# A change to a kernel

A Trainium2 kernel in Tile. Each change is traced through the code before it is run; then its result is given, and at the end why.

## The inputs

From the reference program:

~~~python
D_MODEL = 1024
BATCH = 1
SEQ = 1024
DEPTH = 2
DEC_BATCH = 8
DEC_SEQ = 4
PAST_LEN = 8192
PAGE_SIZE = 128
N_EVEN = (DEPTH + 1) // 2
N_ODD = DEPTH // 2
A_WIDTH = D_MODEL // 2
A_GROUP = 16
A_GROUPS = A_WIDTH // A_GROUP
A_STATE = 64
S5_MIN_STEP = 1e-3
S5_MAX_STEP = 1e-1
B_WIDTH = D_MODEL // 2
B_EXPAND = 128
B_HEADS = B_WIDTH // B_EXPAND
B_KDIM = B_EXPAND
B_VDIM = B_WIDTH // B_HEADS
B_CHUNK = 16
EVEN_SPLITS = tuple(int(s) for s in np.cumsum([A_WIDTH, A_WIDTH, B_WIDTH, B_WIDTH, B_WIDTH]))
EVEN_IN = 2 * A_WIDTH + 4 * B_WIDTH
C_HEAD = 64
C_HEADS = D_MODEL // C_HEAD
C_DECAY_LORA = max(32, int(round(1.8 * D_MODEL ** 0.5 / 32)) * 32)
C_AAA_LORA = max(32, int(round(1.8 * D_MODEL ** 0.5 / 32)) * 32)
C_MV_LORA = max(32, int(round(1.3 * D_MODEL ** 0.5 / 32)) * 32)
C_GATE_LORA = max(32, int(round(0.6 * D_MODEL ** 0.8 / 32)) * 32)
C_VRES_LAYERS = max(N_ODD - 1, 0)
DECAY_SCALE = math.exp(-0.5)
RMS_EPS = 1e-6
GN_EPS = 64e-5
~~~

The reference program's inputs, by name, type and shape:

~~~text
x_prompt: float32 [1, 1024, 1024]
x_sample: float32 [8, 4, 1024]
state_ssm_re: float32 [1, 8, 32, 64]
state_ssm_im: float32 [1, 8, 32, 64]
state_hgrn: float32 [1, 8, 4, 128, 128]
state_wkv: float32 [1, 8, 16, 64, 64]
state_shift: float32 [1, 8, 1024]
norm_w: float32 [2, 1024]
final_norm_w: float32 [1024]
even_w_in: float32 [1, 1024, 3072]
even_w_out: float32 [1, 1024, 1024]
ssm_lambda_re: float32 [1, 32, 64]
ssm_lambda_im: float32 [1, 32, 64]
ssm_log_step: float32 [1, 32]
ssm_b_re: float32 [1, 32, 64, 16]
ssm_b_im: float32 [1, 32, 64, 16]
ssm_c_re: float32 [1, 32, 16, 64]
ssm_c_im: float32 [1, 32, 16, 64]
ssm_d: float32 [1, 32, 16]
ssm_glu_w: float32 [1, 512, 512]
ssm_glu_b: float32 [1, 512]
hgrn_lower_bounds: float32 [1, 512]
hgrn_norm_w: float32 [1, 128]
rw_mix: float32 [1, 6, 1024]
rw_w_rkvz: float32 [1, 4, 1024, 1024]
rw_w0: float32 [1, 1024]
rw_w1: float32 [1, 1024, 64]
rw_w2: float32 [1, 64, 1024]
rw_a0: float32 [1, 1024]
rw_a1: float32 [1, 1024, 64]
rw_a2: float32 [1, 64, 1024]
rw_v0: float32 [0, 1024]
rw_v1: float32 [0, 1024, 32]
rw_v2: float32 [0, 32, 1024]
rw_g1: float32 [1, 1024, 160]
rw_g2: float32 [1, 160, 1024]
rw_k_k: float32 [1, 1024]
rw_k_a: float32 [1, 1024]
rw_r_k: float32 [1, 16, 64]
rw_ln_w: float32 [1, 1024]
rw_ln_b: float32 [1, 1024]
rw_w_o: float32 [1, 1024, 1024]
~~~

## The kernel

This version passes the check below. Parts that the changes do not touch are left out, as marked.

~~~python
# ... lines 1 to 5 stand in the diff
from concourse.masks import make_identity
F32 = mybir.dt.float32
F32R = mybir.dt.float32r
U32 = mybir.dt.uint32
I32 = mybir.dt.int32
AF = mybir.ActivationFunctionType
ALU = mybir.AluOpType
PSUM = bass.MemoryType.PSUM
D = 1024
SEQ = 1024
NB, NS = 8, 4
NT = SEQ + NB * NS
KT = D // 128
CH = 352
NCH = 3
UN = 2
HALF = ((0, 512, ((0, 512),)), (512, 544, ((0, 272), (272, 272))))
# ... lines 23 to 27 left out
class Builder:
    def __init__(self, tc, I, O, dbg=None):
        self.tc, self.nc, self.I, self.O = tc, tc.nc, I, O
# ... lines 31 to 33 left out
        self.stagger, self.lead, self.rate, self.rate1 = 4, 4, 1.3, 2.0
# ... lines 35 to 39 left out
    def dump(self, name, src, idx=None):
        if name in self.dbg:
            dst = self.dbg[name]
            if idx is not None:
                dst = dst[idx]
            self.nc.sync.dma_start(dst, src)
# ... lines 46 to 50 left out
    def dma2(self, out, in_):
        self.nc.scalar.dma_start(out, in_)
# ... lines 53 to 78 left out
    def rstd_rows(self, ss, n):
        nc = self.nc
        nc.scalar.activation(ss, ss, AF.Sqrt, bias=self.eps[:n], scale=1.0 / D)
        nc.vector.reciprocal(out=ss, in_=ss)
    def bcast_cols(self, out, rs, n):
        nc = self.nc
        dg = self.sm.tile([128, 128], F32, tag="dg", name="dg", bufs=1)
        nc.vector.tensor_scalar(out=dg[:n, :n], in0=self.ident[:n, :n], scalar1=rs, scalar2=None, op0=ALU.mult)
        ps = self.pq.tile([128, 128], F32, tag="xs", name="bc", bufs=3)
        nc.tensor.matmul(ps[:, :n], self.ones[:n, :], dg[:n, :n], start=True, stop=True)
        self.evac(out, ps[:, :n], n)
    def load_x(self, xp, hf, keep):
        nc, I, V = self.nc, self.I, self.nc.vector
        c0, n, cuts = HALF[hf]
        rbc = self.rbc[hf]
        xt = []
        for i in ((4,) if hf else ()) + tuple(range(4)):
# ... lines 96 to 100 left out
            for f in range(2):
                nc.scalar.activation(self.evt("sq")[:q, 0:512], t[:q, 512 * f:512 * f + 512], AF.Square,
# ... lines 103 to 106 left out
            if i < 4:
                xt.append(t)
# ... lines 109 to 115 left out
        for k in range(KT):
            x = self.xx.tile([128, 554], F32, tag="xn", name="x", bufs=8)
            ps = self.bank()
# ... lines 119 to 124 left out
            xs.append(self.normed(hf, k, x))
        return xs
    def normed(self, hf, k, x):
        n = HALF[hf][1]
        y = self.evt("xn")
# ... lines 130 to 134 left out
    def reload_x(self, hf):
        c0, n, cuts = HALF[hf]
        xs = []
        for k in range(KT):
            x = self.xx.tile([128, 554], F32, tag="xn", name="x", bufs=8)
            self.dma2(x[:, :n], self.xT_d[k][:, c0:c0 + n])
            xs.append(self.normed(hf, k, x))
        return xs
    def proj_in(self, hf, xs, order):
        nc = self.nc
        W = self.I["even_w_in"][0]
        c0, n, cuts = HALF[hf]
        for m in order:
            w = self.weights2(W[:, 128 * m:128 * m + 128], KT)
            ev = self.evt()
            kind = m // 4
            def out(ps, q0, q):
                if kind in (1, 2, 5):
                    self.load["act"] += 400
                    nc.scalar.activation(ev[:, q0:q0 + q], ps, AF.Silu)
                else:
                    self.evac(ev[:, q0:q0 + q], ps, q)
            self.dense2([(w, xs)], cuts, out)
            if kind == 0:
                self.spill_u(hf, m, ev)
            else:
                self.dma2(self.pr_d[m][:, c0:c0 + n], ev[:, :n])
            self.dump("proj", ev[:, :n], (m, slice(0, 128), slice(c0, c0 + n)))
# ... lines 163 to 165 left out
    def spill_u(self, hf, m, ev):
        G = self.nc.gpsimd
        us = self.keep.tile([128, 8, 80], F32, tag="us", name="us", bufs=2)
        G.tensor_copy(us[:, :, 0:64], ev[:, 0:512].rearrange("p (c s) -> p s c", s=8))
        if hf:
            sam = ev[:, 512:544].rearrange("p (b t) -> p t b", t=NS)
# ... lines 172 to 177 left out
    def s5_params(self, keep, sp):
        nc, I = self.nc, self.I
        T = lambda name, *sh: sp.tile([128, *sh], F32, name=name)
# ... lines 181 to 194 left out
        V, G = nc.vector, nc.gpsimd
        V.tensor_scalar(out=lr, in0=lr, scalar1=-1e-4, scalar2=None, op0=ALU.min)
        ls = T("ls", 32)
        self.dma(ls[:1], I["ssm_log_step"])
        ps = self.pq.tile([128, 32], F32, tag="xs", name="lps", bufs=3)
        nc.tensor.matmul(ps, self.ones[:1, :], ls[:1, :], start=True, stop=True)
        step, lrs, ang, rn, r = T("step", 32), T("lrs", 32), T("ang", 32), T("rn", 32), T("r", 32)
        en, er, ep, ek = T("en", 32), T("er", 32), T("ep", 32), sp.tile([128, 32], I32, name="ek")
# ... lines 203 to 221 left out
        V.tensor_copy(step, ps)
        exp(step, step)
        V.tensor_tensor(out=lrs, in0=lr, in1=step, op=ALU.mult)
        V.tensor_tensor(out=ang, in0=li, in1=step, op=ALU.mult)
# ... lines 226 to 228 left out
        V.tensor_scalar(out=lrs, in0=lrs, scalar1=8.0, scalar2=None, op0=ALU.mult)
# ... lines 230 to 233 left out
        V.tensor_scalar(out=r, in0=r, scalar1=3.1415925, scalar2=-3.1415925, op0=ALU.min, op1=ALU.max)
        sn, hs, cs = T("sn", 32), T("hs", 32), T("cs", 32)
        nc.scalar.activation(sn, r, AF.Sin)
        nc.scalar.activation(hs, r, AF.Sin, scale=0.5)
        V.tensor_tensor(out=cs, in0=hs, in1=hs, op=ALU.mult)
        V.tensor_scalar(out=cs, in0=cs, scalar1=-2.0, scalar2=1.0, op0=ALU.mult, op1=ALU.add)
        t1, t2 = T("t1", 32, 8), T("t2", 32, 8)
        def cmul(e, ore, oim, a, b, n=None):
            x, y = (t1[:, :, 0], t2[:, :, 0]) if n is None else (t1[:, :, :n], t2[:, :, :n])
# ... lines 243 to 250 left out
        pr, pi = T("pr", 32, 9), T("pi", 32, 9)
        V.memset(pr[:, :, 0], 1.0)
        V.memset(pi[:, :, 0], 0.0)
        V.tensor_tensor(out=pr[:, :, 1], in0=mag, in1=cs, op=ALU.mult)
        V.tensor_tensor(out=pi[:, :, 1], in0=mag, in1=sn, op=ALU.mult)
        k = 1
        while k < 8:
            top = [p[:, :, k:k + 1].broadcast_to([128, 32, k]) for p in (pr, pi)]
            cmul(V, pr[:, :, k + 1:2 * k + 1], pi[:, :, k + 1:2 * k + 1],
                 (pr[:, :, 1:k + 1], pi[:, :, 1:k + 1]), top, k)
            k *= 2
        den, nr, cr, ci = T("den", 32), T("nr", 32), T("cr", 32), T("ci", 32)
        V.tensor_tensor(out=den, in0=lr, in1=lr, op=ALU.mult)
        V.tensor_tensor(out=nr, in0=li, in1=li, op=ALU.mult)
        V.tensor_tensor(out=den, in0=den, in1=nr, op=ALU.add)
        V.reciprocal(out=den, in_=den)
        V.tensor_scalar(out=nr, in0=pr[:, :, 1], scalar1=1.0, scalar2=None, op0=ALU.subtract)
        nli = T("nli", 32)
        V.tensor_scalar(out=nli, in0=li, scalar1=-1.0, scalar2=None, op0=ALU.mult)
        cmul(V, cr, ci, (nr, pi[:, :, 1]), (lr, nli))
        V.tensor_tensor(out=cr, in0=cr, in1=den, op=ALU.mult)
        V.tensor_tensor(out=ci, in0=ci, in1=den, op=ALU.mult)
        rr, ri = T("rr", 32, 8), T("ri", 32, 8)
        for s in range(8):
            G.tensor_copy(rr[:, :, s], pr[:, :, 7 - s])
# ... lines 276 to 279 left out
        V.tensor_scalar(out=self.xi, in0=self.xi, scalar1=sgn, scalar2=-1.0, op0=ALU.mult, op1=ALU.mult)
        self.gr, self.gi = K("gr", 32, 9), K("gi", 32, 9)
        V.tensor_scalar(out=self.gr, in0=pr, scalar1=sgn, scalar2=None, op0=ALU.mult)
        V.tensor_scalar(out=self.gi, in0=pi, scalar1=-1.0, scalar2=None, op0=ALU.mult)
        self.a4r, self.a4i = K("a4r", 32), K("a4i", 32)
        V.tensor_copy(self.a4r, pr[:, :, 4])
        V.tensor_scalar(out=self.a4i, in0=pi[:, :, 4], scalar1=sgn, scalar2=-1.0, op0=ALU.mult, op1=ALU.mult)
        V.tensor_scalar(out=sn, in0=sn, scalar1=sgn, scalar2=None, op0=ALU.mult)
        jr, ji = K("jr", 32, 16), K("ji", 32, 16)
        ir, ii = K("ir", 32, 8), K("ii", 32, 8)
        a = (cs, sn)
# ... lines 291 to 294 left out
        for tr, ti, n in ((jr, ji, 16), (ir, ii, 8)):
# ... lines 296 to 300 left out
            while 2 * k < n:
# ... lines 302 to 306 left out
            for h in range(0, n, 8):
                c, d = tr[:, :, h:h + 8], ti[:, :, h:h + 8]
                V.tensor_tensor(out=t1, in0=c, in1=c, op=ALU.mult)
                V.tensor_tensor(out=t2, in0=d, in1=d, op=ALU.mult)
                V.tensor_tensor(out=t1, in0=t1, in1=t2, op=ALU.add)
                V.tensor_scalar(out=t1, in0=t1, scalar1=-0.5, scalar2=1.5, op0=ALU.mult, op1=ALU.add)
                V.tensor_tensor(out=c, in0=c, in1=t1, op=ALU.mult)
                V.tensor_tensor(out=d, in0=d, in1=t1, op=ALU.mult)
# ... lines 315 to 331 left out
    def s5_part(self, sp, m, e):
        nc, I = self.nc, self.I
        V, G = nc.vector, nc.gpsimd
        g0 = 8 * m + 4 * e
        gs = slice(g0, g0 + 4)
        T = lambda name, *sh, bufs=1, dt=F32: sp.tile([128, *sh], dt, tag=name, name=name, bufs=bufs)
# ... lines 338 to 353 left out
        X, Gt, t1, t2 = T("X", 4, 8, 16), T("G", 4, 9, 16), T("ta", 4, 9, 16), T("tb", 4, 9, 16)
        for out, n, pa, pb, sa, sb in ((X, 8, self.xr, self.xi, bst, bsw), (Gt, 9, self.gr, self.gi, cst, csw)):
            for w, o, p, x in ((V, t1, pa, sa), (G, t2, pb, sb)):
                w.tensor_tensor(out=o[:, :, :n], in0=p[:, gs].unsqueeze(3).broadcast_to([128, 4, n, 16]),
                                in1=x[:].unsqueeze(2).broadcast_to([128, 4, n, 16]), op=ALU.mult)
            V.tensor_tensor(out=out, in0=t1[:, :, :n], in1=t2[:, :, :n], op=ALU.add)
        ET, ES = T("ET", 4, 128), T("ES", 4, 128)
        ps = PS(4, 128)
# ... lines 362 to 368 left out
        ps = PS(4, 128)
# ... lines 370 to 374 left out
        V.tensor_tensor(out=dd[:16], in0=self.ident[:16, :16].unsqueeze(1).broadcast_to([16, 4, 16]),
                        in1=self.dT[:16, gs].unsqueeze(2).broadcast_to([16, 4, 16]), op=ALU.mult)
        V.tensor_tensor(out=KK[:16, :, 0:16], in0=KK[:16, :, 0:16], in1=dd[:16], op=ALU.add)
# ... lines 378 to 408 left out
        V.tensor_tensor_scan(out=f2(Ht), data0=f2(dec), data1=f2(r1), initial=0.0, op0=ALU.mult, op1=ALU.add)
        m1, m2, ms = T("r1", 4, 128), T("r2", 4, 128), T("tb", 4, 128)
        G.tensor_tensor(out=m2, in0=Ht, in1=sinn, op=ALU.mult)
        V.tensor_tensor(out=m1, in0=Ht, in1=cosn, op=ALU.mult)
# ... lines 413 to 417 left out
        V.tensor_tensor(out=HP[:, :, 1:128], in0=m1[:, :, 0:127], in1=ms[:, :, 0:127], op=ALU.add)
        V.tensor_tensor(out=self.fin[:, gs].unsqueeze(2), in0=m1[:, :, 127:128], in1=ms[:, :, 127:128], op=ALU.add)
        sf, sg = self.sfin[:, :, gs], T("sg", NB, 4)
        bc = lambda t: t[:, gs].unsqueeze(1).broadcast_to([128, NB, 4])
        V.tensor_tensor(out=sf, in0=self.h0[:, :, gs], in1=bc(self.a4r), op=ALU.mult)
        V.tensor_tensor(out=sg, in0=self.h0s[:, :, gs], in1=bc(self.a4i), op=ALU.mult)
        V.tensor_tensor(out=sf, in0=sf, in1=sg, op=ALU.add)
        V.tensor_tensor(out=sf, in0=sf, in1=sinc[:].rearrange("p g b -> p b g"), op=ALU.add)
# ... lines 426 to 439 left out
        ps = self.pq.tile([128, 128], F32, tag="xs", name="fps", bufs=3)
# ... lines 441 to 453 left out
        nc, G, V = self.nc, self.nc.gpsimd, self.nc.vector
# ... lines 455 to 466 left out
        V.tensor_tensor(out=g[:32].rearrange("p (b t) -> p b t", t=NS),
                        in0=f[:32, 0:32].rearrange("p (b t) -> p b t", t=NS),
                        in1=self.bm[:32].unsqueeze(2).broadcast_to([32, NB, NS]), op=ALU.mult)
        self.cbl = K("cbl", 32, dt=U32)
        V.tensor_copy(self.cbl[:32], g[:32])
        self.rs = K("rs", 544)
# ... lines 473 to 482 left out
    def hgrn_head(self, sp, hf, h):
        nc, I, O = self.nc, self.I, self.O
        V, G, A = nc.vector, nc.gpsimd, nc.scalar
        c0, n, cuts = HALF[hf]
        T = lambda name, *sh, bufs=1, dt=F32: sp.tile([128, *sh], dt, tag=name, name=name, bufs=bufs)
# ... lines 488 to 497 left out
        A.activation(lf, lf, AF.Exp, scale=-1.0)
        A.activation(lf, lf, AF.Ln, bias=self.one)
        V.scalar_tensor_tensor(out=lf, in0=f, scalar=0.0, in1=lf, op0=ALU.min, op1=ALU.subtract)
        b = W("hb")
        V.tensor_tensor_scan(out=b, data0=self.rs[:, :n], data1=lf, initial=0.0, op0=ALU.mult, op1=ALU.add)
# ... lines 503 to 517 left out
        V.tensor_tensor(out=dl, in0=b3[:, :, 127:128], in1=b3[:, :, 111:112], op=ALU.subtract)
        V.tensor_copy(wq[:, 0], r4[:, 0])
        V.tensor_tensor(out=wq[:, 1:4], in0=r4[:, 1:4], in1=dl[:, 0:3].broadcast_to([128, 3, 4]), op=ALU.add)
# ... lines 521 to 527 left out
        V.tensor_tensor(out=v33(b), in0=v33(b), in1=rr.unsqueeze(2).broadcast_to([128, nr, 32]), op=ALU.subtract)
# ... lines 529 to 532 left out
        V.tensor_tensor(out=q, in0=q, in1=b, op=ALU.mult)
# ... lines 534 to 549 left out
        for dst, src, smp in pairs:
# ... lines 551 to 553 left out
            self.evac(dst[:, 0:4], ps, 512)
            if hf:
                ps = PS(128)
                nc.tensor.transpose(ps[:32], smp[:, 512:544] if smp is not None else ke[:].rearrange("p b t -> p (b t)"), self.ident)
                self.evac(dst[:32, 4], ps[:32], 128)
        yield
        att = self.att[h % 2]
        ps = PS(4, 128)
# ... lines 562 to 567 left out
        for i in range(4):
            m, cs = 32 * (i + 1), slice(32 * i, 32 * i + 32)
            V.copy_predicated(att[:m, :, cs], self.cau[:m, cs].unsqueeze(1).broadcast_to([m, 4, 32]), ps[:m, :, cs])
# ... lines 571 to 591 left out
        V.tensor_scalar(out=self.SH[h], in0=St, scalar1=dl[:, 3], scalar2=None, op0=ALU.mult)
        yield
        if hf:
# ... lines 595 to 597 left out
            for s in range(NB):
                cs = slice(512 + NS * s, 512 + NS * s + NS)
                nc.tensor.matmul(ps[:, NS * s:NS * s + NS], S0[:, s], q[:, cs], start=False, stop=s == NB - 1)
# ... lines 601 to 610 left out
        self.dump("o", o, (h, slice(0, 128), slice(c0, c0 + n)))
        sq, rst = W("hl"), W("hb")
        A.activation(sq, o, AF.Square)
        for q0, w in cuts:
            ps = PS(w)
            nc.tensor.matmul(ps, self.ones, sq[:, q0:q0 + w], start=True, stop=True)
            A.activation(rst[:, q0:q0 + w], ps, AF.Ln, scale=1.0 / 128, bias=self.eps)
        A.activation(rst, rst, AF.Exp, scale=-0.5)
        V.scalar_tensor_tensor(out=o, in0=o, scalar=self.hw, in1=rst, op0=ALU.mult, op1=ALU.mult)
# ... lines 620 to 623 left out
    def glu(self, hf, gp):
        nc, V, G = self.nc, self.nc.vector, self.nc.gpsimd
        c0, n, cuts = HALF[hf]
        q = n // 8 + (4 if hf else 0)
        ys = []
        for m in range(4):
            yl = gp.tile([128, 8, 72], F32, tag="yl", name="yl", bufs=2)
            self.dma2(yl[:, :, :q], self.y_d[m][:, :, 64 * hf:64 * hf + q])
# ... lines 632 to 635 left out
            ys.append(y)
# ... lines 637 to 639 left out
        for m in range(4):
            w = self.weights2(self.I["ssm_glu_w"][0, :, 128 * m:128 * m + 128], 4)
            za = gp.tile([128, 544], F32, tag="za", name="za", bufs=2)
            self.dma2(za[:, :n], self.pr_d[4 + m][:, c0:c0 + n])
            G.tensor_tensor(out=za[:, :n], in0=za[:, :n], in1=ys[m][:, :n], op=ALU.mult)
            ev = self.evt()
            self.dense2([(w, xs)], cuts, lambda ps, q0, w: nc.scalar.activation(
                ev[:, q0:q0 + w], ps, AF.Sigmoid, bias=self.glub[:, m:m + 1]))
            V.tensor_tensor(out=ev[:, :n], in0=ev[:, :n], in1=za[:, :n], op=ALU.mult)
            cat.append(self.cut(ev, n))
            yield
        self.cat = cat
    def proj_out(self, hf):
        nc, V = self.nc, self.nc.vector
        c0, n, cuts = HALF[hf]
        xs = list(self.cat)
        for h in range(4):
            t = self.evt("o")
            self.dma2(t[:, :n], self.cat_d[h][:, c0:c0 + n])
            xs.append(self.cut(t, n))
        yield
        for m in range(KT):
            w = self.weights2(self.I["even_w_out"][0, :, 128 * m:128 * m + 128], KT)
            if hf:
                r = self.evt("res")
            else:
                x = self.xx.tile([128, 554], F32, tag="xn", name="h1", bufs=8)
                self.xn.append(x)
                r = x[:, 1:545]
            self.dma2(r[:, :n], self.xT_d[m][:, c0:c0 + n])
            self.dense2([(w, xs)], cuts, lambda ps, q0, q: V.tensor_tensor(
                out=r[:, q0:q0 + q], in0=r[:, q0:q0 + q], in1=ps, op=ALU.add))
            self.dma2(self.h1_d[m][:, c0:c0 + n], r[:, :n])
            self.dump("h1", r[:, :n], (m, slice(0, 128), slice(c0, c0 + n)))
            yield
    def pools(self, st):
        P = lambda name, **kw: st.enter_context(self.tc.tile_pool(name=name, bufs=1, **kw))
        self.dp, self.wp, self.xx, self.ev = P("dps", space=PSUM), P("w"), P("x"), P("e")
# ... lines 678 to 682 left out
    def weights2(self, src, nk, m=128, name="w"):
        with self.tc.high_priority():
            wh = self.wp.tile([128, nk, m], F32R, tag="wh", name=f"{name}h", bufs=2)
            wl = self.wp.tile([128, nk, m], F32R, tag="wl", name=f"{name}l", bufs=2)
            for k in range(0, nk, 4):
                ws = self.wp.tile([128, 4, m], F32, tag="ws", name=f"{name}s", bufs=2)
                if isinstance(src, tuple):
                    for i, x in enumerate(src):
                        self.dma2(ws[64 * i:64 * i + 64], x[:, 128 * k:128 * k + 512].rearrange("p (k m) -> p k m", m=m))
                else:
                    self.dma2(ws, src.rearrange("(k p) m -> p k m", p=128)[:, k:k + 4])
                self.wcount += 1
                self.split(wh[:, k:k + 4], wl[:, k:k + 4], ws, lo_pool=self.wcount % 8 < self.wpool)
        return wh, wl
    def stage(self, tag, *sh, dt=F32):
        return self.prep.tile([128, *sh], dt, tag=tag, name=tag, bufs=2 if tag in ("ek", "es", "ea", "er") else 1)
    def bank(self):
        return self.dp.tile([128, 512], F32, tag="d", name="dps", bufs=self.banks["d"])
    def dense2(self, parts, cuts, out, m=128):
        terms = [(u, k, v) for (wh, wl), xs in parts for k, (a, b) in enumerate(xs) for u, v in ((wh, a), (wh, b), (wl, a))]
        for c0, n in cuts:
            p = self.bank()[:m, :n]
# ... lines 705 to 708 left out
    def norm1(self, hf, temp):
        nc, V, G, A = self.nc, self.nc.vector, self.nc.gpsimd, self.nc.scalar
        c0, n, cuts = HALF[hf]
        T = lambda tag, *sh, bufs=1: self.ev.tile([128, *sh], F32, tag=tag, name=tag, bufs=bufs)
        acc, rs = temp(), temp()
        if hf:
            hs = T("mt", 288, bufs=2)[:, 0:256].rearrange("p (k t) -> p k t", t=32)
            self.xn = []
            for k in range(KT):
# ... lines 718 to 720 left out
                self.xn.append(x)
# ... lines 722 to 730 left out
        for p0, q in cuts:
            ps = self.bank()
            nc.tensor.matmul(ps[:, :q], self.ones, acc[:, p0:p0 + q], start=True, stop=True)
            A.activation(rs[:, p0:p0 + q], ps[:, :q], AF.Sqrt, bias=self.eps, scale=1.0 / D)
        V.reciprocal(out=rs[:, :n], in_=rs[:, :n])
        for k, x in enumerate(self.xn):
            V.scalar_tensor_tensor(out=x[:, 1:513], in0=x[:, 1:513], scalar=self.nw1[:, k:k + 1], in1=rs[:, 0:512],
                                   op0=ALU.mult, op1=ALU.mult)
            if hf:
                smp = x[:, 513:553].rearrange("p (b t) -> p b t", t=NS + 1)
                s3 = lambda t: t.rearrange("p (b t) -> p b t", t=NS)
                V.scalar_tensor_tensor(out=smp[:, :, 1:5], in0=s3(hs[:, k]), scalar=self.nw1[:, k:k + 1],
                                       in1=s3(rs[:, 512:544]), op0=ALU.mult, op1=ALU.mult)
# ... lines 744 to 752 left out
        if hf:
            lo = self.stage("BK", KT, 128)
# ... lines 755 to 767 left out
    def l1_constants(self, kp):
        nc, V = self.nc, self.nc.vector
        K = lambda name, *sh: kp.tile([128, *sh], F32, name=name)
        sl = self.stage("BK", KT, 128)
        self.dma(sl[:8].rearrange("p k f -> p (k f)"), self.I["state_shift"][0])
        ps = self.PS(KT, NB)
# ... lines 774 to 787 left out
    def mixed(self, hf, m):
        V, A = self.nc.vector, self.nc.scalar
        c0, n, cuts = HALF[hf]
        xs = []
        with self.tc.high_priority():
            for k, x in enumerate(self.xn):
# ... lines 794 to 796 left out
                for p0 in (0, 256):
                    t, y = (self.ev.tile([128, 288], F32, tag=g, name=g, bufs=2) for g in ("mt", "mx"))
# ... lines 799 to 809 left out
                xs.append((xh, xl))
        return xs
    def lora_weights(self, names):
        with self.tc.high_priority():
            T = lambda tag: self.wp.tile([128, KT, 128], F32R, tag=tag, name=tag, bufs=2)
            plain, scaled = (T("wh"), T("wl")), (T("wh"), T("wl"))
            for k in range(0, KT, 4):
                ws, wm = (self.wp.tile([128, 4, 128], F32, tag="ws", name="ws", bufs=2) for i in range(2))
                for i, (nm, m) in enumerate(names):
                    cs = slice(64 * i, 64 * i + 64)
                    self.dma2(ws[:, :, cs], self.I[f"rw_{nm}1"][0].rearrange("(k p) m -> p k m", p=128)[:, k:k + 4])
                    j = m * KT + k
                    self.nc.gpsimd.tensor_tensor(out=wm[:, :, cs], in0=ws[:, :, cs], op=ALU.mult,
# ... lines 823 to 826 left out
    def plain(self, hf):
        V, A, G = self.nc.vector, self.nc.scalar, self.nc.gpsimd
        c0, n, cuts = HALF[hf]
        xs = []
        with self.tc.high_priority():
            for k, x in enumerate(self.xn):
# ... lines 833 to 839 left out
                xs.append((h, l))
        return xs
    def difference(self, hf):
        V, A, G = self.nc.vector, self.nc.scalar, self.nc.gpsimd
        c0, n, cuts = HALF[hf]
        xs = []
        with self.tc.high_priority():
            for k, x in enumerate(self.xn):
                h, l = self.pair(n)
                for p0 in (0, 256):
                    d = self.ev.tile([128, 288], F32, tag="mt", name="mt", bufs=2)
# ... lines 851 to 858 left out
                xs.append((h, l))
        return xs
    def second(self, t):
        src = self.I["rw_g2"][0, :, 128 * t:128 * t + 128]
        T = lambda tag, dt: self.gp.tile([128, 2, 128], dt, tag=tag, name=tag, bufs=1 if dt == F32 else 2)
        with self.tc.high_priority():
            ws, wh, wl = T("w2s", F32), T("w2h", F32R), T("w2l", F32R)
            self.dma2(ws[:, 0], src[0:128])
            self.dma2(ws[0:32, 1], src[128:160])
            self.split(wh[:, 0], wl[:, 0], ws[:, 0])
            self.split(wh[0:32, 1], wl[0:32, 1], ws[0:32, 1])
            self.evac(wh[32:64, 1], ws[0:32, 1], 128)
            self.evac(wh[64:96, 1], wl[0:32, 1].bitcast(F32), 128)
        return wh, wl
    def product(self, ps, w, x, c0, n, first, last):
        (wh, wl), (xh, xl) = w, x
        cs = slice(c0, c0 + n)
        self.nc.tensor.matmul(ps, wh, xh[:, cs], start=first, stop=False)
        self.nc.tensor.matmul(ps, wh, xl[:, cs], start=False, stop=False)
        self.nc.tensor.matmul(ps, wl, xh[:, cs], start=False, stop=last)
    def evt(self, name="ev"):
        return self.ev.tile([128, 544], F32, tag="ev", name=name, bufs=3)
    def l1_first(self, hf):
        nc, I, V, A = self.nc, self.I, self.nc.vector, self.nc.scalar
        c0, n, cuts = HALF[hf]
        cs = slice(c0, c0 + n)
        lo = self.evt("lora")
        parts = self.lora_weights((("w", 1), ("a", 4)))
        xs = self.plain(hf), self.difference(hf)
        def first(ps, q0, q):
            A.activation(lo[0:64, q0:q0 + q], ps[0:64], AF.Tanh)
            A.activation(lo[64:128, q0:q0 + q], ps[64:128], AF.Copy)
# ... lines 891 to 907 stand in the diff
                w = self.weights2(I["rw_w_rkvz"][0, j, :, 128 * t:128 * t + 128], KT)
                ev = self.evt()
                self.dense2([(w, xs)], cuts, lambda ps, q0, q: self.evac(ev[:, q0:q0 + q], ps, q))
# ... lines 911 to 926 stand in the diff
        xs = self.mixed(hf, 5)
        gs = []
        for r0, m in ((0, 128), (128, 32)):
            w = self.weights2(I["rw_g1"][0, :, r0:r0 + m], KT, m=m)
            t = self.evt("gl")[:, :n]
            self.dense2([(w, xs)], cuts, lambda ps, q0, q: A.activation(t[:m, q0:q0 + q], ps, AF.Sigmoid), m=m)
            if m == 128:
                h, l = (self.gp.tile([128, 544], F32R, tag=x, name=x, bufs=1)[:, :n] for x in ("gh", "gl"))
                with self.tc.high_priority():
                    self.split(h, l, t)
                gs.append((h, l))
# ... lines 938 to 943 left out
        for t in range(KT):
            ms = slice(128 * t, 128 * t + 128)
            w = self.weights2(I["rw_w_rkvz"][0, 3, :, ms], KT)
            ev = self.evt()
            self.dense2([(w, xs)], cuts, lambda ps, q0, q: A.activation(ev[:, q0:q0 + q], ps, AF.Silu))
            wh, wl = self.second(t)
            for q0, q in cuts:
                ps = self.bank()[:, :q]
                self.product(ps, (wh[:, 0], wl[:, 0]), gs[0], q0, q, True, False)
                nc.tensor.matmul(ps, wh[0:96, 1], g[0:96, q0:q0 + q], start=False, stop=True)
                V.tensor_tensor(out=ev[:, q0:q0 + q], in0=ev[:, q0:q0 + q], in1=ps, op=ALU.mult)
            self.dma2(self.g_d[t][:, c0:c0 + n], ev[:, :n])
            if hf:
                self.made["g"] += 1
            yield
    def rwkv_constants(self, kp):
        nc, G, V, I = self.nc, self.nc.gpsimd, self.nc.vector, self.I
# ... lines 961 to 970 left out
        V.tensor_scalar(out=self.omka, in0=vec["k_a"], scalar1=-1.0, scalar2=1.0, op0=ALU.mult, op1=ALU.add)
# ... lines 972 to 996 left out
        V.tensor_scalar(out=self.hkk, in0=vec["k_k"], scalar1=-0.5, scalar2=None, op0=ALU.mult)
# ... lines 998 to 1001 left out
        hs = self.stage("e2", 544)[:, 0:128]
        ps = self.PS(128)
# ... lines 1004 to 1012 left out
    def key_sums(self, hf, p, k):
        nc, V, A = self.nc, self.nc.vector, self.nc.scalar
        c0, n, cuts = HALF[hf]
        T = lambda tag, dt=F32: self.prep.tile([128, 544], dt, tag=tag, name=tag, bufs=1)
        if p % 4 == 0:
            self.ksum = T("ks")
            self.nc.gpsimd.memset(self.ksum[0:98, :n], 1.0)
        q4 = slice(32 * (p % 4), 32 * (p % 4) + 2)
        sq = T("e2")
        A.activation(sq[:, :n], k, AF.Square, scale=self.rwv["k_k"][:, p:p + 1])
        for q0, q in cuts:
            ps = self.PS(q)
            nc.tensor.matmul(ps[q4], self.hcol, sq[:, q0:q0 + q], start=True, stop=True)
            V.tensor_scalar(out=self.ksum[q4, q0:q0 + q], in0=ps[q4], scalar1=1e-24, scalar2=None, op0=ALU.max)
    def key_norms(self, hf):
# ... lines 1028 to 1034 stand in the diff
        V.tensor_tensor(out=z, in0=z, in1=x, op=ALU.mult)
        V.scalar_tensor_tensor(out=y, in0=z, scalar=-3.0, in1=y, op0=ALU.add, op1=ALU.mult)
        h, l = T("kh", F32R), T("kl", F32R)
        self.split(h, l, y)
        self.krst = h, l
    def rwkv_pre(self, hf, p):
        nc = self.nc
        V, G, A = nc.vector, nc.gpsimd, nc.scalar
        T = lambda name, *sh, bufs=1: self.prep.tile([128, *sh], F32, tag=name, name=name, bufs=bufs)
# ... lines 1044 to 1046 left out
        c0, n, cuts = HALF[hf]
        gs = slice(c0, c0 + n)
        k, sw, a, r = (T(x, 544, bufs=2)[:, :n] for x in ("ek", "es", "ea", "er"))
        for t, d in ((k, self.k_d), (sw, self.sw_d), (a, self.a_d), (r, self.r_d)):
            self.dma(t, d[p][:, gs])
        ZR, BK = T("ZR", 8, 2, 64), T("BK", 8, 2, 64)
        t1, t3 = (T(f"e{i}", 544)[:, :n] for i in range(2))
        q4 = slice(32 * (p % 4), 32 * (p % 4) + 2)
        for q0, q in cuts:
            cs = slice(q0, q0 + q)
            ps = self.PS(q)
            for i, y in enumerate(self.krst):
                nc.tensor.matmul(ps, self.hsel[q4], y[q4, cs], start=i == 0, stop=i == 1)
            V.scalar_tensor_tensor(out=t1[:, cs], in0=k[:, cs], scalar=c1(self.hkk), in1=ps, op0=ALU.mult, op1=ALU.mult)
        pr = lambda t: t[:, 0:512].rearrange("p (n c) -> p n c", c=64)
        sm3 = lambda t: t.rearrange("p (b t) -> p b t", t=NS)
        sm = lambda t: t[:, 512:544].rearrange("p (b t) -> p b t", t=NS)
        V.tensor_tensor_scan(out=t3, data0=self.rs1[:, :n], data1=sw, initial=0.0, op0=ALU.mult, op1=ALU.add)
        P = sw
        A.activation(P, t3, AF.Exp, scale=-CDEC)
        A.activation(t3, t3, AF.Exp, scale=CDEC)
        A.activation(PC[:, 8 * hf:8 * hf + 8].unsqueeze(2), pr(P)[:, :, 63:64], AF.Copy)
        if hf:
            A.activation(PC[:, 16:24].unsqueeze(2), sm(P)[:, :, NS - 1:NS], AF.Copy)
        def both(e, x, y, main, j):
            e.tensor_tensor(out=main, in0=pr(x), in1=pr(y), op=ALU.mult)
            if hf:
                e.tensor_tensor(out=SM[:, j], in0=x[:, 512:544], in1=y[:, 512:544], op=ALU.mult)
        for x, d, z in ((pr(t1), pr(P), ZR[:, :, 0]),) + (((sm(t1), sm(P), sm3(SM[:, 0])),) if hf else ()):
            c = x.shape[2]
            V.tensor_tensor(out=z[:, :, 1:c], in0=x[:, :, 1:c], in1=d[:, :, 0:c - 1], op=ALU.mult)
            G.tensor_copy(z[:, :, 0:1], x[:, :, 0:1])
        V.tensor_tensor(out=t1, in0=t1, in1=a, op=ALU.mult)
        both(V, t1, t3, BK[:, :, 0], 3)
        A.activation(a, a, AF.Identity, scale=c1(W["k_a"]), bias=c1(self.omka))
        V.tensor_tensor(out=k, in0=k, in1=a, op=ALU.mult)
        both(V, k, t3, BK[:, :, 1], 4)
        both(G, r, P, ZR[:, :, 1], 1)
        V.scalar_tensor_tensor(out=r, in0=r, scalar=c1(W["r_k"]), in1=k, op0=ALU.mult, op1=ALU.mult)
# ... lines 1086 to 1091 stand in the diff
                hr = slice(64 * h, 64 * h + 64)
                nc.tensor.matmul(ps[hr, c], BK[hr, c, 0], ZR[hr, c, 0], start=True, stop=True)
        Nt = pr(t1)
        V.tensor_tensor(out=Nt, in0=ps, in1=self.cm[:, 0].unsqueeze(1).broadcast_to([128, 8, 64]), op=ALU.mult)
        self.dma(self.n_d[hf][p], Nt)
    def rwkv_inverse(self, hf, b):
        V, G, A = self.nc.vector, self.nc.gpsimd, self.nc.scalar
        T = lambda name, *sh: self.prep.tile([128, *sh], F32, tag=name, name=name, bufs=1)
        N, X, tm = T("sN", 32, 32), T("sX", 32, 32), T("sT", 272)
        for p in range(4):
            for i in range(2):
                for h in range(2):
                    q = 32 * p + 16 * i + 8 * h
                    src = self.n_d[hf][4 * b + p][64 * h + 32 * i:64 * h + 32 * i + 32, :, 32 * i:32 * i + 32]
                    self.dma(N[q:q + 8], src.rearrange("s c t -> c s t"))
        G.memset(X, 0.0)
        G.memset(X[:].rearrange("p s t -> p (s t)")[:, 0:1024:33], 1.0)
        E = V if (hf, b) in self.sub_dve else G
        for j in range(31):
            n = 31 - j
            w = tm[:, 0:(j + 1) * n].rearrange("p (s t) -> p s t", t=n)
            E.tensor_tensor(out=w, in0=X[:, 0:j + 1, j:j + 1].broadcast_to([128, j + 1, n]),
                            in1=N[:, j, j + 1:32].unsqueeze(1).broadcast_to([128, j + 1, n]), op=ALU.mult)
            E.tensor_tensor(out=X[:, 0:j + 1, j + 1:32], in0=X[:, 0:j + 1, j + 1:32], in1=w, op=ALU.subtract)
        G.dma_start(self.x_d[hf][b], X)
        Xn = T("sN", 32, 32)
        A.activation(Xn, X[:].rearrange("q s t -> q t s"), AF.Copy)
        G.dma_start(self.xn_d[hf][b], Xn)
    def chains(self):
        so, lead = self.stagger, self.lead
        todo = [(hf, p) for hf in range(2) for p in range(KT)]
        st = [dict() for _ in todo]
        prep = [[self.rwkv_prep(hf, p, u, st[i]) for u in range(8 // UN)] for i, (hf, p) in enumerate(todo)]
        chain = [self.rwkv_chain(hf, p, st[i]) for i, (hf, p) in enumerate(todo)]
        tail = [self.rwkv_tail(hf, p, st[i]) for i, (hf, p) in enumerate(todo)]
        def advance(g, n=1000, ahead=0):
            with self.tc.high_priority(offset=ahead):
                for _ in range(n):
                    if next(g, self) is self:
# ... lines 1131 to 1137 stand in the diff
                c = slot - so * i
                if 0 <= c + lead < 8 and (c + lead) % UN == 0:
                    self.rwkv_load(hf, p, (c + lead) // UN, st[i])
            for i in range(N):
                c = slot - so * i
                if 0 <= c < 8:
                    advance(prep[i][c // UN], ahead=self.ahead[1])
                    advance(chain[i], 1, self.ahead[0])
# ... lines 1146 to 1157 left out
    def rwkv_load(self, hf, p, u, st):
        T = lambda name, *sh, bufs: self.ch.tile([128, *sh], F32, tag=name, name=name, bufs=bufs)
        c0, n, cuts = HALF[hf]
        cs = slice(8 * hf + UN * u, 8 * hf + UN * u + UN)
        ZR, BK, DT = T("ZR", UN, 2, 64, bufs=self.nzr), T("BK", UN, 2, 64, bufs=self.nbk), self.DT[self.unit % len(self.DT)]
        self.unit += 1
        self.dma(BK, self.bk_d[p][:, cs])
        self.dma(ZR, self.zr_d[p][:, cs])
# ... lines 1166 to 1172 left out
        q = lambda i, h: slice(32 * (p % 4) + 16 * i + 8 * h + UN * u, 32 * (p % 4) + 16 * i + 8 * h + UN * u + UN)
        DA = T("DA", 2, UN, 32, bufs=self.nbk)
# ... lines 1175 to 1180 left out
        st[u] = [ZR, BK, DT, DA, v]
    def rwkv_prep(self, hf, p, u, st):
        nc, pp = self.nc, self.pq
        V, G, A = nc.vector, nc.gpsimd, nc.scalar
        T = lambda name, *sh, bufs=1: self.ch.tile([128, *sh], F32, tag=name, name=name, bufs=bufs)
        PS = lambda *sh: self.PS(*sh, tag="m")
        f2 = lambda t: t.rearrange("p a s -> p (a s)")
        ZR, BK, DT, DA, v = st[u]
        M, BT, L = T("M", UN, 2, 2, 64, bufs=4), T("BT", UN, 128, bufs=4), T("L", UN, 128, bufs=4)
# ... lines 1190 to 1192 left out
        for c in range(UN):
            for h in range(2):
                hr = slice(64 * h, 64 * h + 64)
                nc.tensor.matmul(pm[h][:, c], f2(BK[hr, c]), f2(ZR[hr, c]), start=True, stop=True)
# ... lines 1197 to 1200 left out
        for c in range(UN):
            nc.tensor.transpose(pt[:, c], f2(BK[:, c]), self.ident)
# ... lines 1203 to 1228 left out
    def rwkv_chain(self, hf, p, st):
# ... lines 1230 to 1235 left out
        hrs = [slice(64 * h, 64 * h + 64) for h in range(2)]
        mm = nc.tensor.matmul
        for u in range(8 // UN):
            ZR, BK, DT, DA, v, M, BT, L = st[u]
            Ss = []
            for c in range(UN):
                cc = 8 * hf + UN * u + c
                Ss.append(S)
# ... lines 1244 to 1246 left out
                if S is not None:
                    for h in range(2):
                        mm(px[hrs[h], 0], ZR[hrs[h], c, 0], S[hrs[h]], start=False, stop=True)
# ... lines 1250 to 1268 left out
            for c in range(UN):
                Sc = Ss[c]
                if Sc is not None:
                    for h in range(2):
                        mm(py[hrs[h], c], Sc[hrs[h]], ZR[hrs[h], c, 1], start=True, stop=False)
# ... lines 1274 to 1279 left out
    def rwkv_tail(self, hf, p, st):
        nc, I, O = self.nc, self.I, self.O
        V, G, A = nc.vector, nc.gpsimd, nc.scalar
        c0, n, cuts = HALF[hf]
        c1 = lambda t: t[:, p:p + 1]
        W, y = self.rwv, st["y"][:, :n]
        if hf:
            pt = self.PS(128)
            nc.tensor.transpose(pt[:64], st["S"], self.ident)
            fs = self.ch.tile([128, 128], F32, tag="fs", name="fs", bufs=1)
            self.evac(fs[:64], pt[:64], 128)
            self.dma2(O["p_wkv"][0, 0, 2 * p:2 * p + 2].rearrange("h v k -> v h k"), fs[:64].rearrange("p (h k) -> p h k", h=2))
            yield
            yield from self.rwkv_sample(p, self.SM[p], self.PC[p], y)
        if "y_rw" in self.dbg:
            self.dma(self.dbg["y_rw"][p][:, c0:c0 + n], y)
        T = lambda name, dt=F32: self.prep.tile([128, 544], dt, tag=name, name=name, bufs=1 if name[1].isdigit() else 2)[:, :n]
        bon, v, g = T("ek"), T("es"), T("ea")
        for t, d in ((bon, self.rk_d), (v, self.v_d), (g, self.g_d)):
            self.dma2(t, d[p][:, c0:c0 + n])
        def within(x, ones, each):
            h, l = T("e0", F32R), T("e1", F32R)
            self.split(h, l, x, lo_pool=True)
            for q0, q in cuts:
                cs = slice(q0, q0 + q)
                ps = self.PS(q)
                nc.tensor.matmul(ps, ones, h[:, cs], start=True, stop=False)
                nc.tensor.matmul(ps, ones, l[:, cs], start=False, stop=True)
                each(cs, ps)
        within(bon, self.blkr, lambda cs, ps: V.tensor_tensor(out=v[:, cs], in0=v[:, cs], in1=ps, op=ALU.mult))
        within(y, self.blkmr, lambda cs, ps: V.tensor_tensor(out=y[:, cs], in0=y[:, cs], in1=ps, op=ALU.subtract))
        rst = bon
        self.lnexp(A.activation(rst, y, AF.Square))
        within(rst, self.blkmr, lambda cs, ps: A.activation(rst[:, cs], ps, AF.Ln, bias=self.gneps))
# ... lines 1314 to 1317 left out
        self.dma2(self.o_d[p][:, c0:c0 + n], y)
        yield
    def rwkv_sample(self, p, SM, PC, y):
# ... lines 1321 to 1324 left out
        hrs = [slice(64 * h, 64 * h + 64) for h in range(2)]
        st = I["state_wkv"][0, :, 2 * p:2 * p + 2]
        SS = self.stage("ZR", 2, NB, 64)
        S0, Sk = SS[:, 0], self.prep.tile([128, NB, 128], F32, tag="sN", name="S0k", bufs=1)
        self.dma2(S0, st.rearrange("b h v k -> (h v) b k"))
        for h in range(2):
            self.dma2(Sk[:64, :, hrs[h]], st[:, h].rearrange("b v k -> v b k"))
        pt = PS(128)
        nc.tensor.transpose(pt[:NB], PC[:, 16:24], self.ident)
        pr = T("fs", 128)
        self.evac(pr[:NB], pt[:NB], 128)
        self.dma2(self.pc_d[p].rearrange("h b k -> b h k"), pr[:NB].rearrange("p (h k) -> p h k", h=2))
        PX = self.prep.tile([128, 2, NB, 64], F32, tag="sX", name="PB", bufs=1)
        PB = PX[:, 0]
        for h in range(2):
            src = self.pc_d[p][h]
            self.dma2(PB[hrs[h]], bass.AP(tensor=src.tensor, offset=src.offset, ap=[[0, 64], [1, NB * 64]]))
# ... lines 1342 to 1348 left out
        for h in range(2):
            for b in range(NB):
                ts = slice(NS * b, NS * b + NS)
# ... lines 1352 to 1397 left out
        self.dma2(O["s_wkv"][0, :, 2 * p:2 * p + 2].rearrange("b h v k -> (h v) b k"), S0)
        yield
    def l1_out(self, hf):
        nc, V, G, A = self.nc, self.nc.vector, self.nc.gpsimd, self.nc.scalar
        c0, n, cuts = HALF[hf]
        T = lambda tag, *sh, bufs=1: self.ev.tile([128, *sh], F32, tag=tag, name=tag, bufs=bufs)
        xs = []
        for k in range(KT):
            t = self.evt("o")
            self.dma2(t[:, :n], self.o_d[k][:, c0:c0 + n])
            xs.append(self.cut(t, n))
# ... lines 1409 to 1411 left out
        for m in range(KT):
            w = self.weights2(self.I["rw_w_o"][0, :, 128 * m:128 * m + 128], KT)
            h = self.xx.tile([128, 554], F32, tag="xn", name="h2", bufs=8)
            self.dma2(h[:, :n], self.h1_d[m][:, c0:c0 + n])
            self.dense2([(w, xs)], cuts, lambda ps, q0, q: V.tensor_tensor(
                out=h[:, q0:q0 + q], in0=h[:, q0:q0 + q], in1=ps, op=ALU.add))
            sq = self.evt("sq")
# ... lines 1419 to 1424 left out
            hs.append(h)
            yield
        for i in range(5 if hf else 4):
            q = 128 if i < 4 else 32
            p0 = 128 * i
            ss = self.ev.tile([128, 1], F32, tag="ss", name="ss", bufs=2)
# ... lines 1431 to 1434 left out
            for f in range(2):
                o = T("ev", 544, bufs=3)[:, 0:512]
                ps = self.bank()
# ... lines 1438 to 1443 left out
                dst = (self.O["y_prompt"][0, c0 + p0:c0 + p0 + 128] if i < 4 else
                       self.O["y_sample"].rearrange("b t d -> (b t) d"))
                self.dma(dst[:, 512 * f:512 * f + 512], o[:q])
            yield
    def build(self):
# ... lines 1449 to 1451 left out
        self.pr_d = {m: dt(f"pr{m}", [128, NT]) for m in range(4, 24)}
# ... lines 1453 to 1460 left out
        for nm in ("r", "k", "v", "sw", "a", "g"):
# ... lines 1462 to 1466 left out
        with tc.tile_pool(name="cst", bufs=1) as self.cp:
# ... lines 1468 to 1470 left out
            self.w0, self.a0 = self.vec(I["rw_w0"][0], "w0"), self.vec(I["rw_a0"][0], "a0")
# ... lines 1472 to 1483 left out
    def run(self, *gs, back=None):
        left = [[0.0, 1.0 / r, g] for g, r in gs]
        if back:
            left.append([0.0, 1.0 / back[1], back[0]])
        while any(not back or x[2] is not back[0] for x in left):
# ... lines 1489 to 1492 left out
    def layer0(self, st):
# ... lines 1494 to 1500 left out
        with ExitStack() as s5:
# ... lines 1502 to 1514 left out
            def dense():
                yield from self.proj_in(0, x0, order)
                x1 = self.reload_x(1)
                yield from self.proj_in(1, x1, order)
            def s5s():
                for m in range(4):
                    for e in range(2):
                        yield from self.s5_part(sp, m, e)
                self.s5_finish(sp)
            def heads():
                for hf in range(2):
                    for h in range(4):
                        while not all((k + h, hf) in self.done for k in (8, 12, 16, 20)):
                            yield
                        yield from self.hgrn_head(hp, hf, h)
            hgrn = heads()
            self.run((dense(), 1), (s5s(), self.rate0[0]), back=(hgrn, self.rate0[1]))
        with ExitStack() as t:
            gp = P("glu", t)
            first = self.l1_first(0)
            def rest():
                for hf in range(2):
                    yield from self.glu(hf, gp)
                    while not all(("o", hf, h) in self.done for h in range(4)):
                        yield
                    yield from self.proj_out(hf)
# ... lines 1541 to 1544 left out
                            yield
            self.run((rest(), 1), (hgrn, self.rate0[2]))
        return first
    def layer1(self, first):
        tc, nc = self.tc, self.nc
        self.unit = 0
        self.DT = [self.ch.tile([128, UN, 64], F32, name=f"DT{i}") for i in range(self.nzr + 1)]
        for t in self.DT:
            nc.gpsimd.memset(t, 0.0)
# ... lines 1554 to 1560 stand in the diff
        self.norm1(1, lambda: self.ch.tile([128, 544], F32, tag="y", name="temp", bufs=3))
        self.run((gate, 1))
        self.half_done = False
        def second_half():
            yield from self.l1_first(1)
            yield from self.l1_gate(1)
            while not self.half_done:
                yield
            yield from self.l1_out(0)
        self.run((second_half(), 1), (self.chains(), self.rate))
        self.run((self.l1_out(1), 1))
_INS = ["x_prompt", "x_sample", "state_ssm_re", "state_ssm_im", "state_hgrn", "state_wkv", "state_shift", "norm_w",
        "final_norm_w", "even_w_in", "even_w_out", "ssm_lambda_re", "ssm_lambda_im", "ssm_log_step", "ssm_b_re",
        "ssm_b_im", "ssm_c_re", "ssm_c_im", "ssm_d", "ssm_glu_w", "ssm_glu_b", "hgrn_norm_w", "rw_mix", "rw_w_rkvz",
        "rw_w0", "rw_w1", "rw_w2", "rw_a0", "rw_a1", "rw_a2", "rw_g1", "rw_g2", "rw_k_k", "rw_k_a", "rw_r_k",
# ... lines 1576 to 1579 left out
def kernel(**inputs):
    import numpy as np
    from concourse import bacc
    from concourse.bass_utils import run_bass_kernel_spmd
# ... lines 1584 to 1589 left out
    for name, shape in _OUTS.items():
        O[name] = nc.dram_tensor(f"out_{name}", shape, F32, kind="ExternalOutput").ap()
# ... lines 1592 to 1595 left out
~~~

## The check

Each version is built for the chip and then run in the instruction-level simulator with its race detector on. The run must end, and the outputs must be finite and agree with the reference within bounds. A version can fail by a data race, a semaphore race, a deadlock, NaN or inf, wrong values, a read of memory that it has not written, or a refusal by the build. The simulator fills memory that was never written with NaN and refuses most reads of bytes that still belong to an earlier tile. Tile gives a tile its slot at its first write; tiles of one tag take their slots in the order in which the code first writes them, while other ready work may be reordered; a deadlock over slots is found when the kernel is built.

## Change 1, to the kernel above

~~~diff
--- before.py
+++ after.py
@@ -1,5 +1,6 @@
 import math
 from contextlib import ExitStack
+from functools import partial
 import concourse.bass as bass
 import concourse.tile as tile
 from concourse import mybir
@@ -891,17 +892,7 @@
         self.dense2(list(zip(parts, xs)), cuts, first)
         yield
         wa = self.cut(lo, n)
-        wh, wl = self.weights2((I["rw_w2"][0], I["rw_a2"][0]), KT)
-        for m in range(KT):
-            for r0, bias, dst, name in ((0, self.w0, self.sw_d, "sw"), (64, self.a0, self.a_d, "aa")):
-                rs, ev = slice(r0, r0 + 64), self.evt()
-                for q0, q in cuts:
-                    ps = self.bank()[:, :q]
-                    self.product(ps, (wh[rs, m], wl[rs, m]), (wa[0][rs], wa[1][rs]), q0, q, True, True)
-                    A.activation(ev[:, q0:q0 + q], ps, AF.Sigmoid, bias=bias[:, m:m + 1])
-                self.dma2(dst[m][:, cs], ev[:, :n])
-                self.dump(name, ev[:, :n], (m, slice(0, 128), cs))
-            yield
+        later = []
         for j, m, dst, name in ((0, 0, self.r_d, "r"), (1, 2, self.k_d, "k"), (2, 3, self.v_d, "v")):
             xs = self.mixed(hf, m)
             for t in range(KT):
@@ -911,16 +902,39 @@
                 self.dma2(dst[t][:, cs], ev[:, :n])
                 if name in self.dbg:
                     self.dma(self.dbg[name][t][:, cs], ev[:, :n])
+                if later:
+                    later.pop(0)()
                 if name == "k":
                     self.key_sums(hf, t, ev[:, :n])
                     if t % 4 == 3:
                         self.key_norms(hf)
-                        for p in range(t - 3, t + 1):
-                            self.rwkv_pre(hf, p)
-                        self.rwkv_inverse(hf, t // 4)
+                        later += self.rwkv_ready(hf, t // 4)
                 if name == "v" and hf:
                     self.made["v"] += 1
                 yield
+            if name == "r":
+                wh, wl = self.weights2((I["rw_w2"][0], I["rw_a2"][0]), KT)
+                for m in range(KT):
+                    for r0, bias, dst, name in ((0, self.w0, self.sw_d, "sw"), (64, self.a0, self.a_d, "aa")):
+                        rs, ev = slice(r0, r0 + 64), self.evt()
+                        for q0, q in cuts:
+                            ps = self.bank()[:, :q]
+                            self.product(ps, (wh[rs, m], wl[rs, m]), (wa[0][rs], wa[1][rs]), q0, q, True, True)
+                            A.activation(ev[:, q0:q0 + q], ps, AF.Sigmoid, bias=bias[:, m:m + 1])
+                        self.dma2(dst[m][:, cs], ev[:, :n])
+                        self.dump(name, ev[:, :n], (m, slice(0, 128), cs))
+                    yield
+    def rwkv_ready(self, hf, b):
+        got = []
+        def step(p):
+            if got:
+                self.rwkv_mask(hf, *got.pop())
+            if p < 4:
+                got.append(self.rwkv_pre(hf, 4 * b + p))
+            else:
+                self.rwkv_inverse(hf, b)
+                self.made["x"] += 1
+        return [partial(step, p) for p in range(5)]
     def l1_gate(self, hf):
         nc, I, V, A = self.nc, self.I, self.nc.vector, self.nc.scalar
         c0, n, cuts = HALF[hf]
@@ -1028,7 +1042,7 @@
         V, A = self.nc.vector, self.nc.scalar
         c0, n, cuts = HALF[hf]
         T = lambda tag, dt=F32: self.prep.tile([128, 544], dt, tag=tag, name=tag, bufs=1)[0:98, :n]
-        x, y, z = self.ksum[0:98, :n], T("e2"), T("e0")
+        x, y, z = self.ksum[0:98, :n], T("e2"), T("e1")
         self.lnexp(A.activation(y, x, AF.Ln, scale=4294967296.0))
         A.activation(y, y, AF.Exp, scale=-0.5, bias=self.lnb[0:98])
         A.activation(z, y, AF.Square)
@@ -1086,6 +1100,10 @@
         self.dma(self.rk_d[p][:, gs], r)
         self.dma(self.zr_d[p][:, 8 * hf:8 * hf + 8], ZR)
         self.dma(self.bk_d[p][:, 8 * hf:8 * hf + 8], BK)
+        return p, ZR, BK, t1
+    def rwkv_mask(self, hf, p, ZR, BK, t1):
+        nc, V = self.nc, self.nc.vector
+        pr = lambda t: t[:, 0:512].rearrange("p (n c) -> p n c", c=64)
         ps = self.PS(8, 64)
         for c in range(8):
             for h in range(2):
@@ -1131,7 +1149,7 @@
                         return
         N = len(todo)
         for slot in range(-lead, so * (N - 1) + 12):
-            while any(hf and (c == -lead and self.made["v"] <= p or c == 8 and self.made["g"] <= p)
+            while any(hf and (c == -lead and (self.made["v"] <= p or self.made["x"] < 3 + p // 4) or c == 8 and self.made["g"] <= p)
                       for (hf, p), c in ((x, slot - so * i) for i, x in enumerate(todo))):
                 yield
             for i, (hf, p) in enumerate(todo):
@@ -1554,7 +1572,7 @@
         self.blkr, self.blkmr = (self.ch.tile([128, 128], F32R, name=x) for x in ("blkr", "blkmr"))
         nc.vector.tensor_copy(self.blkr, self.blk)
         nc.vector.tensor_copy(self.blkmr, self.blkm)
-        self.made = {"v": 0, "g": 0}
+        self.made = {"v": 0, "g": 0, "x": 0}
         self.run((first, 1))
         gate = self.l1_gate(0)
         next(gate)
~~~

### Trace

1. Hunks, in order.
- An import of `partial`.
- `l1_first`: the sw/a block (tags "wh", "wl", "ev", the dense bank, reads of `wa`) moves behind the eight "r" steps. A `later` list takes work out of the k step.
- New `rwkv_ready`: five partials per batch of four pairs. It touches `made["x"]`.
- `key_norms`: z moves from tag "e0" to "e1" in `self.prep`.
- `rwkv_pre` now ends by returning p, ZR, BK, t1. New `rwkv_mask` holds the `PS(8, 64)` matmuls, the mask multiply and the store to `n_d`.
- `chains`: the wait adds `self.made["x"] < 3 + p // 4`.
- `made` gains "x".

2. Names in the moved block. The inner loops rebind `m`, `dst` and `name`, starting from `if name == "r":`, which has already been tested. The outer `for j, m, dst, name in` rebinds all four before k. `xs` was formed before `m` changed. `wh`, `wl` and `wa` are written before the inner loop reads them. sw and a reach DRAM before the first `rwkv_pre`, which now comes at k, t=4. This closes at the outer header.

3. Lifetime of `wa`. It now lives across `mixed(hf, 0)` and eight r steps. The definitions of `cut` and `pair` are left out. `xs = self.plain(hf), self.difference(hf)` forms sixteen pairs. One pair of `wa` plus eight of r fits in nine slots, if `cut` uses the same tag. How far layer0 drives `first` before glu(1) is in left-out lines, so that part stays undecided.

4. Trips of `later`. At k, t=3 five steps are appended.
- t=4: pop step 0, pre(0).
- t=5: mask(0), pre(1).
- t=6: mask(1), pre(2).
- t=7: mask(2), pre(3), then key_norms for batch 1, and five more are appended.
- v, t=0: mask(3), inverse(0).
- v, t=1 to 4: pre(4) to pre(7).
- v, t=5: mask(7), inverse(1).

The list is empty before v ends. `self.krst` is replaced at t=7 after pre(3) has read it, because the pop stands above `key_norms`. That order holds.

5. Operands of `rwkv_mask`. `ps` is PSUM read by VectorE, with one PSUM input, and `self.cm` is the other. `t1` is SBUF, BK and ZR are the same tiles, and `pr` is redefined locally. `Nt = pr(t1)` covers columns 0 to 511 of `t1[:, :n]`. Each is legal and the same as before.

6. What is held over a yield? `t1` comes from `t1, t3 = (T(f"e{i}", 544)[:, :n] for i in range(2))`, so it is tag "e0" with bufs=1. ZR and BK are also single slots of `self.prep`. Their last accessors are now in `rwkv_mask`, one generator step later. Within `l1_first`, which tiles of these tags appear between? `key_sums` takes "e2". `key_norms` takes "e2", "e1", "kh" and "kl". The hunk moved z off "e0", since at t=7 pre(3) still holds it; t3 on "e1" has its last accesses in `rwkv_pre`. So for half 0, where `self.run((first, 1))` runs alone, nothing else takes "e0" between pre and mask.

7. Does anything else take "e0" for half 1? There `self.run((second_half(), 1), (self.chains(), self.rate))` interleaves chains at 1.3 steps per step. Chains drives the tails (the exact driving lines, 1146 to 1157, are left out). In `rwkv_tail`, `within` has `h, l = T("e0", F32R), T("e1", F32R)`, with `bufs=1 if name[1].isdigit() else 2`, from the same `self.prep`. So a tail step placed between pre(p) and mask(p) asks for the slot `t1` still owns. Before the change, pre, mask and inverse ran with no yield between, so no tail could stand there.

8. Does a tail land in such a gap? Pair i is chained at slots 4i to 4i+7 and its tail comes after that, inside the `+ 12` bound, one pair per 4 slots. The wait holds the chains at slot 28 (pair 8, c=-4) until `made["v"]` is above 0 and `made["x"]` reaches 3. Half 0 leaves x at 2, and v, t=0 raises x to 3 and v to 1. Then the chains go on, taking one yield per slot as the wait loop suggests. From v, t=1 to t=5 there are four gaps with "e0" held, about 5.2 slots at 1.3 each. Slot 32 needs v above 1 and slot 36 needs v above 2, both met in time; slot 44 is the first needing x of 4. With a tail every 4 slots, at least one falls in a held gap. Tails of pairs near 5 and 6 of half 0 are the candidates, and some may also land in the k gaps t=4 to t=7.

9. Is that only a delay? Take the code order pre(p), tail, mask(p).
- The tail's `self.split(h, l, x, lo_pool=True)` first-writes "e0", so it must wait until `t1` is released.
- `t1` is released after the multiply and `self.dma(self.n_d[hf][p], Nt)` in `rwkv_mask`.
- That multiply reads `ps = self.PS(8, 64)`, so its matmuls must run first.
- The tail's `ps = self.PS(q)` has the same default tag, unlike `tag="m"` in `rwkv_prep`, and stands earlier in the code. Its first write is `nc.tensor.matmul(ps, ones, h[:, cs], ...)`, which reads h.

Tiles of one tag are first written in code order, so mask's PSUM tile waits for the tail's. The tail's waits for h, h waits for t1's slot, and that waits for mask. Reordering of ready work cannot break it, since both PS tiles are in the ordered tag. The cycle is closed: a slot deadlock, found when the kernel is built.

10. Remaining place: the chains wait. `made["x"] < 3 + p // 4` asks 3 for p 0 to 3 and 4 for p 4 to 7; totals are 2 from half 0 and 4 at the end. The second half does not wait on chains before `half_done`, so this wait by itself can be met. It orders the code that loads `x_d` behind the inverse that writes it.

11. Weighing. Names, counts and the `made` gate hold. The deciding matter is "e0", held by `t1` across a yield while a tail's `within` claims the same single slot and an earlier PS tile. The forecast is a deadlock at build time. The remaining doubt lies in the left-out lines that place the tails and define `PS`, and in the undecided life of `wa` in layer0, which could fail in the same way.

Verdict before the run: it deadlocks (chance of passing: 14 in 100).

### Result

The version deadlocked.

~~~text
DeadlockException: Deadlock detected!
Tile Ls_18653 (needed by I-18654, InstMemset from kernel.py::1384) is waiting for a slot of tag 'Ls' (without tag= or offset=, a tile's tag is its name) of pool 'chn' (bufs=1); all of that tag's slots are held by Ls_17880.
Tile sX_16429 (needed by I-16447, InstMemset from kernel.py::1125) is waiting for a slot of tag 'sX' (without tag= or offset=, a tile's tag is its name) of pool 'pre' (bufs=1); all of that tag's slots are held by sX_15155.
Tile e0_14196 (needed by I-14198, InstActivation from kernel.py::62) is waiting for a slot of tag 'e0' (without tag= or offset=, a tile's tag is its name) of pool 'pre' (bufs=1); all of that tag's slots are held by e0_14091.
Tile es_14566 (needed by I-14570, InstDMACopy from kernel.py::48) is waiting for a slot of tag 'es' (without tag= or offset=, a tile's tag is its name) of pool 'pre' (bufs=2); all of that tag's slots are held by es_14191, es_14351.
Tile ea_14567 (needed by I-14571, InstDMACopy from kernel.py::48) is waiting for a slot of tag 'ea' (without tag= or offset=, a tile's tag is its name) of pool 'pre' (bufs=2); all of that tag's slots are held by ea_14192, ea_14352.
Tile ek_14565 (needed by I-14569, InstDMACopy from kernel.py::48) is waiting for a slot of tag 'ek' (without tag= or offset=, a tile's tag is its name) of pool 'pre' (bufs=2); all of that tag's slots are held by ek_14190, ek_14350.
Tile er_14884 (needed by I-14888, InstDMACopy from kernel.py::48) is waiting for a slot of tag 'er' (without tag= or offset=, a tile's tag is its name) of pool 'pre' (bufs=2); all of that tag's slots are held by er_14353, er_14568.
Tile e2_14607 (needed by I-14608, InstActivation from kernel.py::1036) is waiting for a slot of tag 'e2' (without tag= or offset=, a tile's tag is its name) of pool 'pre' (bufs=1); all of that tag's slots are held by e2_14392.
[cut]
~~~

## Why change 1 failed

Another version passed the same check. Against the failing version:

~~~diff
--- before.py
+++ after.py
@@ -1316,7 +1316,7 @@
         for t, d in ((bon, self.rk_d), (v, self.v_d), (g, self.g_d)):
             self.dma2(t, d[p][:, c0:c0 + n])
         def within(x, ones, each):
-            h, l = T("e0", F32R), T("e1", F32R)
+            h, l = T("e2", F32R), T("e1", F32R)
             self.split(h, l, x, lo_pool=True)
             for q0, q in cuts:
                 cs = slice(q0, q0 + q)
~~~

`rwkv_pre` now returns `t1`, a tile of tag "e0" with one slot in pool 'pre', and `rwkv_mask` last uses it a generator step later. Between the two steps, `self.run` can place a `rwkv_tail` of the chains, whose `within` takes `h, l = T("e0", F32R), T("e1", F32R)` from the same pool.

The message shows it: e0_14196, needed by an activation, waits while e0_14091 holds the only slot. The tail's es_14191, ea_14192 and ek_14190 carry numbers just before it, so e0_14196 is likely the tail's h and e0_14091 the held `t1`.

h waits for `t1`'s release, which needs the mask multiply. That multiply needs `ps = self.PS(8, 64)`, written later in the code than the tail's `ps = self.PS(q)`, whose first matmul reads h. If both share a tag, as the same default call suggests, the first-write order closes the cycle; the cut message does not name that edge.

The other waits listed likely follow from it. The rule, one tag's tiles are first written in code order, comes from the stated check.

The repair's `T("e2", F32R)` lets h be written while `t1` is held, a cure. Before the change, `rwkv_pre` and `rwkv_inverse` ran without a yield between them, so no tail came between.

On a chip. The build stops while the instructions are being ordered, so no program exists and nothing reaches a chip.

The trace in hindsight. Step 9 decided it, with 6 and 7 supplying the held slot and the rival claim. A false step: step 4 says "t=7: mask(2), pre(3), then key_norms for batch 1, and five more are appended" and then "The list is empty before v ends", both right, but its "v, t=1 to 4: pre(4) to pre(7)" omits mask(4) to mask(6) at t=2 to 4; the true row is mask and pre together there. Step 8 rested on left-out tail placement and assumed yields per slot; its count of 5.2 slots was a guess that the message supports only in that a tail did meet a held "e0". It put the meeting first in the v gaps, but the message points to a k gap, which step 8 names only as a further chance: e2_14607, numbered after e0_14196, is needed at line 1036 of the failing version, the `AF.Square` activation of `key_sums`, which runs only in k steps. Step 9's shared PSUM tag rests on the unprinted `PS`. Step 3's doubt about `wa` is settled: the repaired version keeps that move and passes.

To carry over. When a tile of a one-slot tag is newly kept across a generator yield, list every first write of that tag in the generators interleaved there, and check whether the holder's last use needs a slot, such as a PSUM one, that the waiting code claims first.
